# A change to a kernel

A Trainium2 kernel in raw Bass for eight cores. Each change is traced through the code before it is run; then its result is given, and at the end why.

## The inputs

From the reference program:

~~~python
D_MODEL = 2048
BATCH = 1
SEQ = 256
DEPTH = 1
GRID_W = 64
NA_HEADS = 16
NA_HEAD_DIM = 64
NA_WIDTH = NA_HEADS * NA_HEAD_DIM
NA_WIN_R = 8
NA_WIN_C = 16
GLA_HEADS = 4
GLA_DK = D_MODEL // (2 * GLA_HEADS)
GLA_DV = D_MODEL // GLA_HEADS
GLA_K = GLA_HEADS * GLA_DK
GLA_V = GLA_HEADS * GLA_DV
GLA_GATE_RANK = 16
GLA_TAU = 16.0
GLA_CHUNK = 64
PEER_HEADS = 8
PEER_NKEYS = 128
PEER_N = PEER_NKEYS * PEER_NKEYS
PEER_DKEY = 256
PEER_TOPK = 16
PEER_BLOCK = 128
PLE_DIM = 256
LN_EPS = 1e-5
DEEPNORM_ALPHA = (2.0 * DEPTH) ** 0.25
DEEPNORM_BETA = (8.0 * DEPTH) ** -0.25
IN_SPLITS = (NA_WIDTH, NA_WIDTH, NA_WIDTH, GLA_K, GLA_K, GLA_V, GLA_V, GLA_GATE_RANK, GLA_GATE_RANK, D_MODEL, D_MODEL)
IN_WIDTH = sum(IN_SPLITS)
IN_SPLIT_POINTS = tuple(int(c) for c in np.cumsum(IN_SPLITS)[:-1])
kernel_name = 'hybrid_natten_gla_peer_encoder'
_drawn_inputs = setup_inputs
def setup_inputs(seed: int = 0) -> dict:
    key = jax.random.key(seed)
    ks = jax.random.split(key, 25)
    def nrm(k, shape, scale):
        return jax.random.normal(k, shape, jnp.float32) * scale
    L, D = DEPTH, D_MODEL
    return {
        'x': nrm(ks[0], (BATCH, SEQ, D), 1.0),
        'p': nrm(ks[1], (L, BATCH, SEQ, PLE_DIM), 1.0),
        'ln_emb_g': 1.0 + nrm(ks[2], (D,), 0.02),
        'ln_emb_b': nrm(ks[3], (D,), 0.02),
        'w_in': nrm(ks[4], (L, D, IN_WIDTH), D ** -0.5),
        'b_in': nrm(ks[5], (L, IN_WIDTH), 0.01),
        'na_rpb': nrm(ks[6], (L, NA_HEADS, 2 * NA_WIN_R - 1, 2 * NA_WIN_C - 1), 0.1),
        'gla_gk_up_f': nrm(ks[7], (L, GLA_GATE_RANK, GLA_K), GLA_GATE_RANK ** -0.5),
        'gla_gk_bias_f': nrm(ks[8], (L, GLA_K), 0.01),
        'gla_gk_up_b': nrm(ks[9], (L, GLA_GATE_RANK, GLA_K), GLA_GATE_RANK ** -0.5),
        'gla_gk_bias_b': nrm(ks[10], (L, GLA_K), 0.01),
        'gla_norm_g': 1.0 + nrm(ks[11], (L, GLA_DV), 0.02),
        'w_proj_a': nrm(ks[12], (L, NA_WIDTH, D), NA_WIDTH ** -0.5),
        'w_proj_b': nrm(ks[13], (L, GLA_V, D), GLA_V ** -0.5),
        'w_out': nrm(ks[14], (L, D, D), DEEPNORM_BETA * D ** -0.5),
        'ln_a_g': 1.0 + nrm(ks[15], (L, D), 0.02),
        'ln_a_b': nrm(ks[16], (L, D), 0.02),
        'peer_wq': nrm(ks[17], (L, D, PEER_HEADS * PEER_DKEY), D ** -0.5),
        'peer_sub_keys': nrm(ks[18], (L, PEER_HEADS, 2, PEER_NKEYS, PEER_DKEY // 2), (PEER_DKEY // 2) ** -0.5),
        'peer_u': nrm(ks[19], (L, PEER_N, D), D ** -0.5),
        'peer_v': nrm(ks[20], (L, PEER_N, D), DEEPNORM_BETA),
        'w_ple': nrm(ks[21], (L, PLE_DIM, D), DEEPNORM_BETA * PLE_DIM ** -0.5),
        'w_ple_gate': nrm(ks[22], (L, D, D), D ** -0.5),
        'ln_b_g': 1.0 + nrm(ks[23], (L, D), 0.02),
        'ln_b_b': nrm(ks[24], (L, D), 0.02),
    }
def setup_inputs(seed=0):
    import zlib
    import numpy as np
    out = dict(_drawn_inputs(seed))
    spreads = {}
    factors = {'b_in': 2.969,
     'na_rpb': 2.956,
     'gla_gk_bias_f': 8.0,
     'gla_gk_bias_b': 8.0,
     'gla_norm_g': 3.68,
     'ln_b_g': 2.88,
     'ln_b_b': 2.837}
    for name, (base, spread) in spreads.items():
        noise = np.random.default_rng([zlib.crc32(name.encode()), seed]).standard_normal(out[name].shape)
        drawn = base * np.exp(spread * noise) if base else spread * noise
        out[name] = jnp.asarray(drawn.astype(out[name].dtype))
    for name, factor in factors.items():
        out[name] = (out[name] * factor).astype(out[name].dtype)
    return out
~~~

## The kernel

This version passes the check below. Parts that the changes do not touch are left out, as marked.

~~~python
from contextlib import ExitStack
import concourse.bass as bass
from concourse import mybir
CORES = 8
P = 128
D = 2048
T = 256
OWN = T // CORES
KC = D // P
FOLD = P // OWN
FW = D // FOLD
BLOCKS = T // P
# ... lines 13 to 15 left out
GLA_K = GLA_HEADS * DK
KB = GLA_K // P
PEER_HEADS, NKEYS, TOPK = 8, 128, 16
HP = 2 * PEER_HEADS
SLOTS = PEER_HEADS * TOPK * OWN // P
# ... lines 21 to 37 left out
RING = 9
# ... lines 39 to 43 left out
TILES_OF = {"gq": 8, "nq": 8, "gk": 8, "nk": 8, "nv": 8, "gg": KC, "ga": KC, "gb": KC, "gv": KC, "pa": NA_W // P,
# ... lines 45 to 48 left out
def _stream():
    lights = [(m, k) for m in SPREAD for k in range(TILES_OF[m])]
    heavies = [(m, k) for m in HEAVY for k in range(TILES_OF[m])]
    order, done, share = [], 0, 0
# ... lines 53 to 60 left out
STREAM = _stream()
AT = {tile: n for n, tile in enumerate(STREAM)}
DONE = {m: AT[m, n - 1] + 1 for m, n in TILES_OF.items()}
GATHERS = len(STREAM)
ROWS_RING = 6
# ... lines 66 to 71 stand in the diff
SHORT = (["gq_t", "nq_t", "att", "att_t", "h_own", "row_sums"] +
         [f"att_h{n}" for n in range(KC // 4)] +
         ["norm", "na_s0", "na_s1", "na_p0", "na_p1", "o_t", "na_out", "na_out_t", "m_t", "a_sum", "a_var", "h2_t"] +
         [f"rows{n}" for n in range(FOLD)] +
         ["pq_t", "key_scores", "b_sum", "b_var"])
SHORT_AT = {name: n for n, name in enumerate(SHORT)}
FOLDED = ["a_g", "a_b", "b_g", "b_b", "norm", "gg", "ga", "gb", "gv", "q"]
K_IDENT = 0
K_GROUP = K_IDENT + P
K_SAME = K_GROUP + P
K_TOKEN = K_SAME + P
# ... lines 83 to 89 stand in the diff
V_NV = V_NK + KB
V_RANK = V_NV + KB
V_COLS = V_RANK + 1
class Line:
    def __init__(self, eng, sem, nop=False):
        self.eng, self.sem, self.n, self.nop = eng, sem, 0, nop
    def step(self, ins):
        self.n += 1
        ins.then_inc(self.sem, 1)
        self.eng.wait_ge(self.sem, self.n)
        if self.nop:
            self.eng.nop(nofuse=True)
def encoder_layer(nc, x_in, consts, vectors, folded, na_bias, w_in, w_rank, decay_up,
                  w_proj_a, w_proj_b, w_out, p_t, w_ple, peer_wq, keys, w_ple_gate, peer_u, peer_v, out):
    F32, U32, BF16 = mybir.dt.float32, mybir.dt.uint32, mybir.dt.bfloat16
    ALU, ACT, AX = mybir.AluOpType, mybir.ActivationFunctionType, mybir.AxisListType
    with ExitStack() as ctx:
        def sb(name, cols, dt=F32):
            return ctx.enter_context(nc.sbuf_tensor(name, [P, cols], dt))
        def sem(name):
            return ctx.enter_context(nc.semaphore(name))
        ring = sb("weight_ring", RING * TILE)
        const = sb("constants", K_COLS)
# ... lines 113 to 116 left out
        logs = sb("decay_logs", 2 * BLOCKS * GLA_K)
# ... lines 118 to 134 left out
        tmp = sb("folded_tmp", FW)
        cur = sb("folded_sum", FW)
        h2 = sb("h2_own", FW)
        rest = sb("residual2", FW)
        t_a = sb("transposed_a", FW)
        t_b = sb("transposed_b", FW)
# ... lines 141 to 147 stand in the diff
        ln_shift = sb("norm_shift", 1)
        small = sb("small", 32)
# ... lines 150 to 158 stand in the diff
        pair_p = sb("pair_pos", 2 * TOPK, U32)
        ranks = sb("pair_ranks", 4 * TOPK, U32)
        logs_abs = decay[:, 0:2 * BLOCKS * GLA_K]
        att_h = decay[:, 0:KC * P]
        na_v = logs[:, 0:NA_W + FAR_V]
# ... lines 164 to 166 left out
        rows = xn[:, D:2 * D]
# ... lines 168 to 178 left out
        row_of = decay[:, 0:D].bitcast(BF16)
        col_of = logs[:, 0:D].bitcast(BF16)
# ... lines 181 to 190 stand in the diff
        ident = const[:, K_IDENT:K_IDENT + P]
        same = const[:, K_SAME:K_SAME + P]
        group = const[:, K_GROUP:K_GROUP + P]
# ... lines 194 to 200 stand in the diff
            return m.unsqueeze(2).to_broadcast([P, BLOCKS, GLA_HEADS, OWN])
        def near_of(k):
            return logs[:, k * P:(k + 1) * P]
# ... lines 204 to 210 left out
        def folded_table(name, a=0, b=FW):
            n = FOLDED.index(name)
            return 32 * (n % 4), n // 4 * FW + a, n // 4 * FW + b
        def column(at):
            return vec[:, at:at + 1]
        def slot(pos, a=0, b=TILE, p0=0, p1=P):
# ... lines 217 to 223 stand in the diff
            return homes[rows_place(n)][:, a:b]
        def rows_count(n):
            return sum(rows_place(i) == rows_place(n) for i in range(n + 1))
        landed = [sem(f"tile_landed_{n}") for n in range(RING)]
        gathered = [sem(f"rows_gathered_{n}") for n in range(V_RING)]
        x_landed = [sem(f"x_landed_{n}") for n in range(2 * BLOCKS)]
        ident_landed, fold_landed, tables_landed, own_landed, keys_landed = (sem(n) for n in (
            "ident_landed", "folded_landed", "tables_landed", "own_landed", "keys_landed"))
        tile_used, hidden_done, rows_used = sem("tile_used"), sem("hidden_done"), sem("rows_used")
        consts_set = sem("consts_set")
        dve_line, act_line, top_line = sem("dve_line"), sem("act_line"), sem("top_line")
        emb_var, emb_std, emb_shift = sem("emb_var"), sem("emb_std"), sem("emb_shift")
        normed = [sem("normed_0"), sem("normed_1")]
        turned, feat_act, feat_dve = sem("x_turned"), sem("features_act"), sem("features_dve")
        rank_taken, z_min, z_abs = (sem(n) for n in ("rank_taken", "z_min", "z_abs"))
        log_done, logs_ready, decayed = sem("log_done"), sem("logs_ready"), sem("decayed")
        logs_scanned, exponents_ready, decay_taken = sem("logs_scanned"), sem("exponents_ready"), sem("decay_taken")
        same_run_set, near_ready = sem("same_run_set"), sem("near_ready")
        short_done = sem("short_done")
        short_taken = [sem("short_taken_6"), sem("short_taken_7")]
        light_taken = [sem("light_taken_4"), sem("light_taken_5")]
        heavy_act, heavy_dve = sem("all_tokens_taken_act"), sem("all_tokens_taken_dve")
        att_ready, sums_ready, shift_ready = sem("att_ready"), sem("row_sums_ready"), sem("att_shift_ready")
        gg_sig, a_sig, b_sig, rms_done = (sem(n) for n in ("gla_gate_sig", "sig_a_ready", "sig_b_ready", "rms_done"))
        na_max, na_exp, na_probs = sem("na_max"), sem("na_exp"), sem("na_probs")
        gains_done = sem("gains_done")
        merged, ln_square, h2_ready, out_ready = (sem(n) for n in (
            "merged", "ln_square", "h2_ready", "out_ready"))
        ple_sig, rest_ready, gates_shifted, gates_exp = (sem(n) for n in (
            "ple_sig", "residual2_ready", "gates_shifted", "gates_exp"))
        experts_ready, gelu_done, weights_ready = sem("experts_ready"), sem("gelu_done"), sem("expert_weights_ready")
        picks_coded, counted, held_ready, held_turned = (sem(n) for n in (
            "picks_coded", "experts_counted", "experts_held", "held_turned"))
        held_taken, picks_turned, picks_taken, ranked = (sem(n) for n in (
# ... lines 258 to 265 stand in the diff
        def wait_short(eng, name):
            eng.wait_ge(short_done, SHORT_AT[name] + 1)
        def wait_short_taken(eng, name):
            n = SHORT_AT[name]
            eng.wait_ge(short_taken[n % 2], n // 2 + 1)
        def wait_light_taken(eng, m):
            n = LIGHT_AT[m]
            eng.wait_ge(light_taken[n % 2], n // 2 + 1)
# ... lines 274 to 282 left out
        def _(sp):
# ... lines 284 to 292 left out
            for tt in range(BLOCKS):
                for half in range(2):
                    a = tt * D + half * (D // 2)
                    sp.dma_start(xn[:, a:a + D // 2],
                                 x_in[2 * tt + half]).then_inc(x_landed[2 * tt + half], 16)
            sp.dma_start(const[:, 0:K_SAME], consts[:, 0:K_SAME]).then_inc(ident_landed, 16)
            sp.dma_start(vec[:], vectors).then_inc(ident_landed, 16)
            for r in range(4):
                sp.dma_start(fold[32 * r:32 * r + FOLD, :], folded[r]).then_inc(fold_landed, 16)
            for pos, (m, k) in enumerate(STREAM):
                if (m, k) == ("up", 0):
                    sp.dma_start(const[:, K_SAME:K_COLS], consts[:, K_SAME:K_COLS]).then_inc(tables_landed, 16)
                if pos >= RING:
                    sp.wait_ge(tile_used, pos - RING + 1)
                dst, src = source(m, k)
                sp.dma_start(dst, src).then_inc(landed[pos % RING], 16)
            sp.wait_ge(out_ready, 1)
            sp.dma_start(out, tmp[:]).then_inc(out_stored, 16)
            sp.wait_ge(out_stored, 16)
        @block.gpsimd
        def _(pool):
            pool.wait_ge(tile_used, AT["gk", 0])
# ... lines 315 to 321 left out
                pool.tensor_copy(near_of(k).rearrange("p (r c) -> p r c", c=OWN), h[:, :, 0:OWN]).then_inc(near_ready, 1)
                pool.tensor_copy(far_of(k).rearrange("p (r c) -> p r c", c=NEAR_COLS - OWN), h[:, :, OWN:NEAR_COLS]).then_inc(near_ready, 1)
# ... lines 324 to 360 stand in the diff
                return pe.matmul(dst, lhs, rhs, start=start, stop=stop, skip_group_check=True)
            def spread(dst, name, a=0, b=FW, stop=True):
                p, a, b = folded_table(name, a, b)
                return mm(dst, group[p:p + FOLD, :], fold[p:p + FOLD, a:b], True, stop)
            def arrive(pos):
                pe.wait_ge(landed[pos % RING], 16 * (pos // RING + 1))
# ... lines 367 to 378 left out
            def low_rank():
# ... lines 380 to 385 left out
                ins.then_inc(tile_used, 1)
            def expand(d):
# ... lines 388 to 397 left out
                ins.then_inc(tile_used, 1)
            def own_columns(c):
                return lambda k: h_t[:, k * T:k * T + OWN]
            def blocks_of(t):
                return lambda c: lambda k: t[:, k % 4 * P + k // 4 * OWN:k % 4 * P + (k // 4 + 1) * OWN]
# ... lines 403 to 559 left out
                wait_short_taken(pe, "na_out")
                turn("na_out_t", nq, 2)
            def final_gains():
# ... lines 563 to 569 stand in the diff
                return t[:, a + n * P:a + (n + 1) * P]
            def count_experts():
                pe.wait_ge(picks_coded, 1)
                for t in range(OWN):
# ... lines 574 to 579 stand in the diff
                    for t in range(4):
                        ins = mm(bank(1 + n % 3, t * P, (t + 1) * P), by_token(row_of, 4 * n + t), ident_b, True, True)
                    ins.then_inc(picks_turned, 1)
            def rank_experts():
                pe.wait_ge(held_ready, 1)
                mm(bank(0, P, 2 * P), held, ident_b, True, True).then_inc(held_turned, 1)
                pe.wait_ge(held_taken, 1)
                mm(bank(0, 2 * P, 3 * P), held_t, above, True, False)
                mm(bank(0, 2 * P, 3 * P), above, total, False, True).then_inc(ranked, 1)
            def look_up():
                pe.wait_ge(ranks_split, 1)
                pe.wait_ge(picks_taken, OWN // 4)
                for n in range(OWN // 4):
                    if n >= 3:
                        pe.wait_ge(lookup_taken, n - 2)
                    for t in range(4):
                        dst = bank(1 + n % 3, t * P, (t + 1) * P)
# ... lines 597 to 615 stand in the diff
            def norm_sums(x, m, n):
                wait_light_taken(pe, m)
# ... lines 618 to 620 left out
            def repeat_rows(c):
# ... lines 622 to 624 left out
                mm(bank(short_bank(name)), same[r, :], h2[r, :], True, True).then_inc(short_done, 1)
            def key_scores():
                wait_short_taken(pe, "pq_t")
# ... lines 628 to 648 left out
            after = {n: [] for n in range(len(STREAM))}
            first = AT["up", 1] + 6
            after[first + 2 * KB].append(gq_turned)
            after[first + 2 * KB + 1].append(nq_turned)
            first = AT["gk", 7] + 8
# ... lines 654 to 660 left out
            first = AT["nk", 7] + 3
# ... lines 662 to 664 left out
            first = AT["nv", 7] + 2
            after[first + 2].append(na_values)
            after[first + 3].append(na_out_turned)
            after[first + 4].append(final_gains)
            for c in range(FOLD):
# ... lines 670 to 680 stand in the diff
                         "pa": (lambda c: lambda k: y_t[:, k * OWN:(k + 1) * OWN], None),
                         "pb": (blocks_of(t_a), None), "wo": (blocks_of(t_b), None),
                         "wq": (blocks_of(t_a), None), "pg": (blocks_of(t_a), None),
                         "ple": (lambda c: lambda k: p_own[:, k * OWN:(k + 1) * OWN], None)}
            for pos, (m, k) in enumerate(STREAM):
# ... lines 686 to 709 left out
                elif m in HEAVY:
                    heavy(m, k)
                else:
                    lhs, table = weight_of[m]
                    light(m, k, lhs, table)
# ... lines 715 to 728 stand in the diff
        def _(act):
            line = Line(act, act_line)
            def taken(name, ins):
                ins.then_inc(short_taken[SHORT_AT[name] % 2], 1)
            def copy_short(name, dst, a=0, b=FW):
# ... lines 734 to 751 left out
            act.wait_ge(tile_used, AT["rank", 0] + 1)
# ... lines 753 to 756 left out
            half = BLOCKS * GLA_K
            for d in range(2):
                act.wait_ge(z_min, d + 1)
                act.activation(logs_abs[:, d * half:(d + 1) * half], ps[:, 0:half], ACT.Abs).then_inc(z_abs, 1)
# ... lines 761 to 768 left out
            def take_light(m, dst, func, scale=1.0, width=FW):
                act.wait_ge(tile_used, DONE[m])
# ... lines 771 to 788 left out
            def take_heavy(m, at, dst, step, tokens):
                act.wait_ge(tile_used, DONE[m])
# ... lines 791 to 796 left out
            take_light("gg", tmp[:], ACT.Sigmoid).then_inc(gg_sig, 1)
# ... lines 798 to 813 left out
            act.wait_ge(tile_used, DONE["gv"])
# ... lines 815 to 817 left out
            act.wait_ge(tile_used, DONE["nv"])
            act.activation(na_v[:, 0:FW], bank(0), ACT.Copy).then_inc(heavy_act, 1)
            copy_short("m_t", t_b[:])
            def norm_spread(x):
                name = f"{x}_var"
                wait_short_taken(act, f"{x}_sum")
                act.activation(tmp[:], cur[:], ACT.Square, bias=small[:, 1:2], accum_out=small[:, 2:3]).then_inc(ln_square, 1)
# ... lines 825 to 830 stand in the diff
                copy_short(f"rows{c}", rows[:, c * FW:(c + 1) * FW])
            act.wait_ge(h2_ready, 1)
            light_out("wq", take_light("wq", tmp[:], ACT.Copy))
            copy_short("pq_t", t_b[:])
            copy_short("key_scores", scores)
            act.wait_ge(gates_shifted, 1)
            act.activation(gate[:], gate[:], ACT.Exp).then_inc(gates_exp, 1)
            for n in range(OWN // 4):
                act.wait_ge(picks_turned, n + 1)
                act.activation(row_t[:, n * FW:(n + 1) * FW], bank(1 + n % 3), ACT.Copy).then_inc(picks_taken, 1)
# ... lines 841 to 853 stand in the diff
        def _(dve):
            line = Line(dve, dve_line)
# ... lines 856 to 864 left out
            for tt in range(BLOCKS):
# ... lines 866 to 874 left out
                if tt == 0:
                    dve.wait_ge(emb_var, 1)
                    dve.scalar_tensor_tensor(out=ln_shift[:], in0=ln_mv[:, 0:1], scalar=-1.0, in1=ln_sd[:, 1:2],
                                             op0=ALU.mult, op1=ALU.mult).then_inc(emb_shift, 1)
                else:
                    dve.wait_ge(emb_var, 2)
                    v = xn[:, tt * D:(tt + 1) * D]
                    dve.tensor_scalar(v, v, ln_mv[:, 2 * tt:2 * tt + 1], ln_sd[:, 2 * tt + 1:2 * tt + 2],
                                      ALU.subtract, ALU.mult).then_inc(normed[1], 1)
# ... lines 884 to 890 left out
            half = BLOCKS * GLA_K
            for d in range(2):
                dve.wait_ge(tile_used, AT["up", d] + 1)
                dve.tensor_scalar(logs[:, d * half:(d + 1) * half], ps[:, 0:half], 0.0, None, ALU.min).then_inc(z_min, 1)
            dve.wait_ge(z_min, 2)
            for d in range(2):
                dve.wait_ge(log_done, d + 1)
                v = logs[:, d * half:(d + 1) * half]
                dve.tensor_tensor(v, v, logs_abs[:, d * half:(d + 1) * half], ALU.subtract).then_inc(logs_ready, 1)
            dve.wait_ge(same_run_set, 1)
            for d in range(2):
                dve.wait_ge(logs_ready, d + 1)
                v = logs[:, d * half:(d + 1) * half]
                dve.tensor_tensor_scan(v, k_t[:], v, 0.0, ALU.mult, ALU.add).then_inc(logs_scanned, 1)
# ... lines 905 to 1052 left out
            wait_short_taken(dve, "key_scores")
# ... lines 1054 to 1085 left out
            dve.scalar_tensor_tensor(out=experts[:], in0=row_col[:, 0:2 * TOPK], scalar=float(NKEYS),
                                     in1=row_col[:, 2 * TOPK:4 * TOPK], op0=ALU.mult, op1=ALU.add).then_inc(experts_ready, 1)
# ... lines 1088 to 1092 left out
            def spread_by(x, n):
                return x.unsqueeze(2).to_broadcast([P, OWN, n])
            def along(x, n):
                return x.unsqueeze(1).to_broadcast([P, OWN, n])
            def by_token(t, n):
                return t.rearrange("p (t n) -> p t n", n=n)
            def code_picks():
# ... lines 1100 to 1118 stand in the diff
                dve.tensor_copy(rank_hi, rank_u[:, 2 * P:3 * P]).then_inc(ranks_split, 1)
            def take_ranks(n):
                dve.wait_ge(looked_up, n + 1)
                if n >= 4:
                    dve.wait_ge(lookup_taken, n - 3)
                for t in range(4):
                    at = 4 * n + t
                    ins = dve.scalar_tensor_tensor(out=looked[:, at % 16 * P:(at % 16 + 1) * P], in0=bank(1 + n % 3, t * P, (t + 1) * P), scalar=1.0,
# ... lines 1127 to 1164 stand in the diff
                wait_light_taken(dve, "pg")
                dve.wait_ge(tile_used, DONE["ple"])
                line.step(dve.tensor_tensor(rest[:], sig_a[:], bank(LIGHT_BANK["ple"]), ALU.mult))
# ... lines 1168 to 1197 stand in the diff
            layer_norm("b", 2, 2, 3, tmp, out_ready)
def _own_tokens(core):
    import numpy as np
    first = core * OWN
    down = first % GRID_W >= GRID_W // 2
    order = (first + OWN - 1 - np.arange(T) if down else first + np.arange(T)) % T
# ... lines 1204 to 1208 left out
def _constants(core):
    import numpy as np
    own, order, _, down = _own_tokens(core)
# ... lines 1212 to 1214 left out
    c[:, K_SAME:K_SAME + P] = p % OWN == q % OWN
    c[:, K_GROUP:K_GROUP + P] = p % 32 == q // OWN
# ... lines 1217 to 1222 stand in the diff
        seen.reshape(2, BLOCKS, P, OWN).transpose(2, 0, 1, 3).reshape(P, -1))
    return c
def _shared(a):
# ... lines 1226 to 1234 left out
    tiles = []
    for m, at in IN_COLS.items():
        rows = D // TILES_OF[m] // P
# ... lines 1238 to 1244 left out
def _of_core(a, core):
    import numpy as np
    own, order, near, down = _own_tokens(core)
# ... lines 1248 to 1294 left out
~~~

## The check

Each version is built for the chip and then run in the instruction-level simulator with its race detector on. The run must end, and the outputs must be finite and agree with the reference within bounds. A version can fail by a data race, a semaphore race, a deadlock, NaN or inf, wrong values, a read of memory that it has not written, or a refusal by the build. The simulator fills memory that was never written with NaN and refuses most reads of bytes that still belong to an earlier tile.

## Change 1, to the kernel above

~~~diff
--- before.py
+++ after.py
@@ -66,6 +66,15 @@
 TURN = 9
 U_RING = 2 + ROWS_RING
 V_RING = U_RING + (RING - ROWS_RING) + 2
+SHARED = 4
+ALL_TILES = SLOTS + SHARED
+def _rows_order(first, every):
+    order = list(range(SLOTS))
+    for k in range(SHARED):
+        order.insert(first + every * k, SLOTS + k)
+    return order
+U_ROWS = _rows_order(14, 3)
+V_ROWS = _rows_order(20, 2)
 LIGHT = SPREAD + LATE + ("y",)
 LIGHT_AT = {m: n for n, m in enumerate(LIGHT)}
 LIGHT_BANK = {m: 4 + n % 2 for n, m in enumerate(LIGHT)}
@@ -83,7 +92,8 @@
 K_MASK = K_TOKEN + OWN
 K_IOTA = K_MASK + 2 * BLOCKS * OWN
 K_PART = K_IOTA + P
-K_COLS = K_PART + 1
+K_TURN = K_PART + 1
+K_COLS = K_TURN + P
 V_GAIN, V_SHIFT = 0, KC
 V_GK = 2 * KC
 V_NK = V_GK + KB
@@ -141,7 +151,7 @@
         p_own = sb("p_t_own", PLE // P * OWN)
         ones = sb("ones", P)
         eps = sb("eps", 1)
-        w_sel = sb("expert_weight_sel", SLOTS * OWN)
+        w_sel = sb("expert_weight_sel", ALL_TILES * OWN)
         ln_st = sb("norm_stats", BLOCKS * 4 * 6)
         ln_mv = sb("norm_mean_var", 2 * BLOCKS)
         ln_sd = sb("norm_std", 2 * BLOCKS)
@@ -150,9 +160,10 @@
         hidden = sb("hidden", 3 * SLOTS)
         gate = sb("expert_gate", SLOTS)
         experts = sb("expert_index", SLOTS, U32)
-        experts_v = sb("expert_index_once", SLOTS, U32)
-        pick = sb("picks_by_token", 8 * OWN)
+        experts_once = sb("expert_index_once", ALL_TILES, U32)
+        pick = sb("picks_by_token", 10 * OWN)
         pick_u = sb("pick_ranks", 3 * OWN, U32)
+        rank_f = sb("rank_values", P)
         rank_u = sb("expert_ranks", 3 * P, U32)
         small_b = sb("rank_tables", 7 * P, BF16)
         top_i = sb("top_index", 4 * TOPK, U32)
@@ -181,10 +192,11 @@
         row_t = k_t[:, 0:D].bitcast(BF16)
         place_of = decay[:, 0:OWN * P]
         tile_of = logs[:, D:2 * D]
-        tile_w = logs[:, 0:OWN * SLOTS]
+        shared_t = logs[:, 0:D]
         looked = h_t[:, 0:OWN // 2 * P]
         held, held_t, total, above, ident_b, rank_hi, rank_lo = (small_b[:, n * P:(n + 1) * P] for n in range(7))
-        row_p, col_p, id_p, rank_p, tile_p, line_p, w_p, spare_p = (pick[:, n * OWN:(n + 1) * OWN] for n in range(8))
+        row_p, col_p, id_p, rank_p, tile_p, line_p, gate_p, code_p = (pick[:, n * OWN:(n + 1) * OWN] for n in range(8))
+        once_p = pick[:, 8 * OWN:10 * OWN]
         ps = ctx.enter_context(nc.psum_tensor("psum", [P, 8 * FW], F32))
         def bank(n, a=0, b=FW, p0=0, p1=P):
             return ps[p0:p1, n * FW + a:n * FW + b]
@@ -194,7 +206,8 @@
         token = const[:, K_TOKEN:K_TOKEN + OWN]
         iota = const[:, K_IOTA:K_IOTA + TOPK]
         iota_all = const[:, K_IOTA:K_IOTA + P]
-        iota_tile = const[:, K_IOTA:K_IOTA + SLOTS]
+        iota_tile = const[:, K_IOTA:K_IOTA + SHARED]
+        turn_groups = const[:, K_TURN:K_TURN + P]
         def mask(d):
             a = K_MASK + d * BLOCKS * OWN
             m = const[:, a:a + BLOCKS * OWN].rearrange("p (j i) -> p j i", j=BLOCKS)
@@ -217,7 +230,7 @@
             s = pos % RING * TILE
             return ring[p0:p1, s + a:s + b]
         def rows_place(n):
-            return n % U_RING if n < SLOTS else (U_RING + n - SLOTS) % V_RING
+            return n % U_RING if n < ALL_TILES else (U_RING + n - ALL_TILES) % V_RING
         def rows_slot(n, a=0, b=TILE):
             homes = ([xn[:, 0:D], h_t[:, D:2 * D]] + [slot(GATHERS + i) for i in range(ROWS_RING)] +
                      [slot(GATHERS + i) for i in range(ROWS_RING, RING)] + [k_t[:, 0:D], h_t[:, 0:D]])
@@ -258,8 +271,13 @@
             "held_taken", "picks_turned", "picks_taken", "experts_ranked"))
         ranks_split, looked_up, lookup_taken, placed = (sem(n) for n in (
             "ranks_split", "ranks_looked_up", "lookup_taken", "picks_placed"))
-        listed, once_ready, weights_placed, weights_moved = (sem(n) for n in (
-            "experts_listed", "experts_once_ready", "weights_placed", "weights_moved"))
+        listed, once_ready, rows_coded, once_coded = (sem(n) for n in (
+            "experts_listed", "experts_once_ready", "pick_rows_coded", "once_coded"))
+        once_turned, shared_ready, shared_turned, shared_taken = (sem(n) for n in (
+            "once_turned", "shared_list_ready", "shared_turned", "shared_taken"))
+        shared_scored, shared_summed, shared_hidden, shared_gelu = (sem(n) for n in (
+            "shared_scored", "shared_summed", "shared_hidden", "shared_gelu"))
+        shared_weights = sem("shared_weights_ready")
         out_stored = sem("out_stored")
         def short_bank(name):
             return 6 + SHORT_AT[name] % 2
@@ -324,37 +342,44 @@
             wait_short(pool, f"att_h{KC // 4 - 1}")
             pool.dma_start(key_t, keys).then_inc(keys_landed, 16)
             pool.wait_ge(experts_ready, 1)
-            for n in range(2 * SLOTS):
-                g = n % SLOTS
-                if n < SLOTS:
-                    if n == 1:
-                        pool.wait_ge(picks_coded, 1)
-                    elif 2 <= n < U_RING:
-                        pool.wait_ge(tile_used, GATHERS + n - 2 - RING + 1)
-                    elif n >= U_RING:
-                        pool.wait_ge(hidden_done, n - U_RING + 1)
-                    pool.indirect_dma_start(
-                        out=rows_slot(n), out_offset=None, in_=peer_u,
-                        in_offset=bass.IndirectOffsetOnAxis(ap=experts[:, g:g + 1], axis=0),
-                    ).then_inc(gathered[rows_place(n)], 16)
-                    continue
-                if g == 0:
+            def index_of(r):
+                return experts[:, 0:1] if r == 0 else experts_once[:, r:r + 1]
+            def wait_u_done(n):
+                r = U_ROWS[n]
+                if r < SLOTS:
+                    pool.wait_ge(hidden_done, r + 1)
+                else:
+                    pool.wait_ge(shared_turned, 4 * (r - SLOTS + 1))
+            for n, r in enumerate(U_ROWS):
+                if n == 1:
                     pool.wait_ge(once_ready, 1)
-                if g < RING - ROWS_RING:
-                    pool.wait_ge(tile_used, GATHERS + ROWS_RING + g - RING + 1)
-                elif g == RING - ROWS_RING:
-                    pool.wait_ge(looked_up, OWN // 4)
-                elif g == RING - ROWS_RING + 1:
-                    pool.wait_ge(lookup_taken, OWN // 4)
-                elif g < V_RING:
-                    pool.wait_ge(hidden_done, SLOTS - V_RING + g + 1)
-                else:
-                    pool.wait_ge(rows_used, g - V_RING + 1)
+                if r == SLOTS:
+                    pool.wait_ge(shared_ready, 1)
+                if 2 <= n < U_RING:
+                    pool.wait_ge(tile_used, GATHERS + n - 2 - RING + 1)
+                elif n >= U_RING:
+                    wait_u_done(n - U_RING)
                 pool.indirect_dma_start(
-                    out=rows_slot(n), out_offset=None, in_=peer_v,
-                    in_offset=bass.IndirectOffsetOnAxis(ap=experts_v[:, g:g + 1], axis=0),
+                    out=rows_slot(n), out_offset=None, in_=peer_u,
+                    in_offset=bass.IndirectOffsetOnAxis(ap=index_of(r), axis=0),
                     bounds_check=NKEYS * NKEYS - 1, oob_is_err=False,
                 ).then_inc(gathered[rows_place(n)], 16)
+            for m, r in enumerate(V_ROWS):
+                if m < RING - ROWS_RING:
+                    pool.wait_ge(tile_used, GATHERS + ROWS_RING + m - RING + 1)
+                elif m == RING - ROWS_RING:
+                    pool.wait_ge(looked_up, OWN // 4)
+                elif m == RING - ROWS_RING + 1:
+                    pool.wait_ge(lookup_taken, OWN // 4)
+                elif m < V_RING:
+                    wait_u_done(max(n for n in range(ALL_TILES) if rows_place(n) == rows_place(ALL_TILES + m)))
+                else:
+                    pool.wait_ge(rows_used, m - V_RING + 1)
+                pool.indirect_dma_start(
+                    out=rows_slot(ALL_TILES + m), out_offset=None, in_=peer_v,
+                    in_offset=bass.IndirectOffsetOnAxis(ap=index_of(r), axis=0),
+                    bounds_check=NKEYS * NKEYS - 1, oob_is_err=False,
+                ).then_inc(gathered[rows_place(ALL_TILES + m)], 16)
         @block.tensor
         def _(pe):
             def mm(dst, lhs, rhs, start, stop):
@@ -563,7 +588,7 @@
                 spread(bank(0), "a_g")
                 spread(bank(1), "a_b").then_inc(gains_done, 1)
             def last_gains():
-                pe.wait_ge(lookup_taken, OWN // 4)
+                pe.wait_ge(shared_taken, 4 * SHARED)
                 spread(bank(2), "b_g")
                 spread(bank(3), "b_b").then_inc(gains_done, 1)
             def by_token(t, n, a=0):
@@ -574,6 +599,7 @@
                     ins = mm(bank(0, 0, P), by_token(row_of, t), by_token(col_of, t), t == 0, t == OWN - 1)
                 ins.then_inc(counted, 1)
             def turn_picks():
+                pe.wait_ge(rows_coded, 1)
                 for n in range(OWN // 4):
                     if n >= 3:
                         pe.wait_ge(picks_taken, n - 2)
@@ -597,19 +623,54 @@
                         mm(dst, by_token(row_t, 4 * n + t), rank_hi, True, False)
                         ins = mm(dst, by_token(row_t, 4 * n + t), rank_lo, False, True)
                     ins.then_inc(looked_up, 1)
-            def list_experts():
+            def turn_once():
+                pe.wait_ge(once_coded, 1)
+                mm(bank(0, 3 * P, 3 * P + 2 * OWN), turn_groups, once_p, True, True).then_inc(once_turned, 1)
+            def list_shared():
                 pe.wait_ge(placed, 1)
+                w = 3 * SHARED
                 for t in range(OWN):
-                    ins = mm(bank(0, 3 * P, 3 * P + 2 * SLOTS), by_token(place_of, t),
-                             tile_of[:, t * 2 * SLOTS:(t + 1) * 2 * SLOTS], t == 0, t == OWN - 1)
+                    ins = mm(bank(0, t * w, (t + 1) * w), by_token(place_of, t), tile_of[:, t * w:(t + 1) * w], True, True)
                 ins.then_inc(listed, 1)
-            def place_weights():
-                pe.wait_ge(weights_placed, 1)
-                for t in range(OWN):
-                    ins = mm(bank(0, t * SLOTS, (t + 1) * SLOTS), by_token(place_of, t),
-                             tile_w[:, t * SLOTS:(t + 1) * SLOTS], True, True)
-                    if t % 16 == 15:
-                        ins.then_inc(weights_moved, 1)
+            def turn_shared(j):
+                k, q = j // 4, j % 4
+                n = U_ROWS.index(SLOTS + k)
+                if q == 0:
+                    pe.wait_ge(gathered[rows_place(n)], 16 * rows_count(n))
+                if j >= 3:
+                    pe.wait_ge(shared_taken, j - 2)
+                for c in range(FOLD):
+                    ins = pe.transpose(bank(1 + j % 3, c * P, (c + 1) * P), rows_slot(n, (4 * q + c) * P, (4 * q + c + 1) * P),
+                                       ident)
+                ins.then_inc(shared_turned, 1)
+            def score_shared(j):
+                k, q = j // 4, j % 4
+                pe.wait_ge(shared_taken, j + 1)
+                if q == 0 and k >= 2:
+                    pe.wait_ge(shared_summed, k - 1)
+                for c in range(FOLD):
+                    a = (j % 4 * FOLD + c) * P
+                    ins = mm(bank(6 + k % 2, 0, P, OWN * c, OWN * (c + 1)), blocks_of(t_a)(c)(4 * q + c),
+                             shared_t[:, a:a + P], q == 0, q == 3)
+                ins.then_inc(shared_scored, 1)
+            def sum_shared(k):
+                pe.wait_ge(shared_summed, k + 1)
+                mm(bank(4, k * OWN, (k + 1) * OWN), tmp[:, k * P:(k + 1) * P], token, True,
+                   True).then_inc(shared_hidden, 1)
+            def hidden_of_shared():
+                wait_light_taken(pe, "pg")
+                wait_short_taken(pe, f"rows{FOLD - 1}")
+                wait_short_taken(pe, "pq_t")
+                wait_short_taken(pe, "key_scores")
+                pe.wait_ge(lookup_taken, OWN // 4)
+                for j in range(4 * SHARED + 2):
+                    if j < 4 * SHARED:
+                        turn_shared(j)
+                    if j >= 2:
+                        score_shared(j - 2)
+                    if j >= 6 and (j - 2) % 4 == 1:
+                        sum_shared((j - 2) // 4 - 1)
+                sum_shared(SHARED - 1)
             def add_groups(name, col):
                 short_free(pe, name)
                 mm(bank(short_bank(name), 0, 1), same, small[:, col:col + 1], True, True).then_inc(short_done, 1)
@@ -670,11 +731,11 @@
                 after[AT["wq", 2 + 2 * c]].append(lambda c=c: repeat_rows(c))
             after[AT["pg", 0]].append(pq_turned)
             after[AT["pg", 1]].append(key_scores)
-            after[AT["pg", 12]].append(count_experts)
-            after[AT["pg", 13]].append(turn_picks)
-            after[AT["pg", 14]].append(rank_experts)
-            after[AT["pg", 15]].append(look_up)
-            after[AT["ple", 1]] += [last_gains, list_experts]
+            after[AT["pg", 10]].append(turn_picks)
+            after[AT["pg", 11]] += [count_experts, rank_experts]
+            after[AT["pg", 12]].append(look_up)
+            after[AT["pg", 13]].append(turn_once)
+            after[AT["ple", 1]] += [list_shared, hidden_of_shared, last_gains]
             weight_of = {"gq": (own_columns, ("q", 0, 256)), "nq": (own_columns, ("q", 256, 512)),
                          "gg": (own_columns, ("gg",)), "ga": (own_columns, ("ga",)), "gb": (own_columns, ("gb",)),
                          "gv": (lambda c: lambda k: att_h[:, k * P + c * OWN:k * P + (c + 1) * OWN], ("gv",)),
@@ -715,14 +776,14 @@
                 for short in after[pos]:
                     short()
             wait_light_taken(pe, LIGHT[LIGHT_AT["y"] - 2])
-            place_weights()
-            pe.wait_ge(weights_ready, 2)
-            for g in range(SLOTS):
-                n = SLOTS + g
+            pe.wait_ge(weights_ready, 1)
+            pe.wait_ge(shared_weights, 1)
+            for m, r in enumerate(V_ROWS):
+                n = ALL_TILES + m
                 pe.wait_ge(gathered[rows_place(n)], 16 * rows_count(n))
                 for c in range(FOLD):
-                    ins = mm(bank(LIGHT_BANK["y"], 0, FW, OWN * c, OWN * (c + 1)), w_sel[:, g * OWN:(g + 1) * OWN],
-                             rows_slot(n, c * FW, (c + 1) * FW), g == 0, g == SLOTS - 1)
+                    ins = mm(bank(LIGHT_BANK["y"], 0, FW, OWN * c, OWN * (c + 1)), w_sel[:, r * OWN:(r + 1) * OWN],
+                             rows_slot(n, c * FW, (c + 1) * FW), m == 0, m == ALL_TILES - 1)
                 ins.then_inc(rows_used, 1)
             norm_sums("b", "y", 2)
         @block.scalar
@@ -825,6 +886,9 @@
                 wait_short(act, name)
                 ins = act.activation(small[:, 3:4], bank(short_bank(name), 0, 1), ACT.Sqrt, bias=eps[:], scale=1.0 / D)
                 taken(name, ins)
+            def sum_of_shared(k):
+                act.wait_ge(shared_scored, 4 * (k + 1))
+                act.activation(tmp[:, k * P:(k + 1) * P], bank(6 + k % 2, 0, P), ACT.Copy).then_inc(shared_summed, 1)
             norm_spread("a")
             copy_short("h2_t", t_a[:])
             for c in range(FOLD):
@@ -841,13 +905,19 @@
             act.wait_ge(held_turned, 1)
             act.activation(held_t, bank(0, P, 2 * P), ACT.Copy).then_inc(held_taken, 1)
             light_out("pg", take_light("pg", sig_a[:], ACT.Sigmoid))
-            for half in range(2):
-                a, b = half * SLOTS // 2, (half + 1) * SLOTS // 2
-                act.wait_ge(hidden_done, b)
-                act.activation(hidden[:, SLOTS + a:SLOTS + b], hidden[:, a:b], ACT.Gelu).then_inc(gelu_done, 1)
-            by_tile = w_sel[:].rearrange("p (g t) -> p t g", t=OWN)
-            act.wait_ge(weights_moved, 1)
-            act.activation(by_tile[:, 0:16], bank(0).rearrange("p (t g) -> p t g", g=SLOTS), ACT.Copy).then_inc(weights_ready, 1)
+            act.wait_ge(lookup_taken, OWN // 4)
+            for j in range(4 * SHARED):
+                act.wait_ge(shared_turned, j + 1)
+                if j >= 4:
+                    act.wait_ge(shared_scored, j - 3)
+                act.activation(shared_t[:, j % 4 * FW:(j % 4 + 1) * FW], bank(1 + j % 3), ACT.Copy).then_inc(shared_taken, 1)
+                if j >= 6 and j % 4 == 2:
+                    sum_of_shared(j // 4 - 1)
+            sum_of_shared(SHARED - 1)
+            act.wait_ge(shared_hidden, SHARED)
+            act.activation(cur[:, 0:SHARED * OWN], bank(4, 0, SHARED * OWN), ACT.Gelu).then_inc(shared_gelu, 1)
+            act.wait_ge(hidden_done, SLOTS)
+            act.activation(hidden[:, SLOTS:2 * SLOTS], hidden[:, 0:SLOTS], ACT.Gelu).then_inc(gelu_done, 1)
             act.activation(small[:, 24:25], eps[:], ACT.Sqrt)
             norm_spread("b")
         @block.vector
@@ -1100,19 +1170,26 @@
                 dve.tensor_copy(ident_b, ident)
                 dve.tensor_scalar(above, iota_all, const[:, K_PART:K_PART + 1], None, ALU.is_gt)
                 dve.transpose(row_p, row_col[:, 0:2 * TOPK])
+                dve.transpose(gate_p, gate[:])
                 line.step(dve.transpose(col_p, row_col[:, 2 * TOPK:4 * TOPK]))
+                line.step(dve.scalar_tensor_tensor(out=code_p, in0=token[:, 0:1].to_broadcast([P, OWN]), scalar=-4.0 * NKEYS,
+                                                   in1=row_p, op0=ALU.mult, op1=ALU.add))
                 dve.scalar_tensor_tensor(out=id_p, in0=row_p, scalar=float(NKEYS), in1=col_p, op0=ALU.mult, op1=ALU.add)
-                dve.tensor_tensor(by_token(row_of, P), along(iota_all, P), spread_by(row_p, P), ALU.is_equal)
+                dve.tensor_tensor(by_token(row_of, P), along(iota_all, P), spread_by(code_p, P),
+                                  ALU.is_equal).then_inc(rows_coded, 1)
                 dve.tensor_tensor(by_token(col_of, P), along(iota_all, P), spread_by(col_p, P),
                                   ALU.is_equal).then_inc(picks_coded, 1)
             def hold_experts():
                 dve.wait_ge(counted, 1)
-                line.step(dve.tensor_scalar(held, bank(0, 0, P), 1.0, None, ALU.min))
+                line.step(dve.tensor_scalar(held, bank(0, 0, P), 1.5, None, ALU.is_ge))
                 line.step(dve.tensor_reduce(small[:, 26:27], held, AX.X, ALU.add))
                 dve.tensor_scalar(total, ones[:], small[:, 26:27], None, ALU.mult).then_inc(held_ready, 1)
             def split_ranks():
                 dve.wait_ge(ranked, 1)
-                line.step(dve.tensor_copy(rank_u[:, 0:P], bank(0, 2 * P, 3 * P)))
+                line.step(dve.scalar_tensor_tensor(out=rank_f[:], in0=bank(0, 2 * P, 3 * P), scalar=1.0, in1=held, op0=ALU.add,
+                                                   op1=ALU.mult))
+                line.step(dve.scalar_tensor_tensor(out=rank_u[:, 0:P], in0=rank_f[:], scalar=SHARED * P + 0.5, in1=rank_f[:],
+                                                   op0=ALU.is_lt, op1=ALU.mult))
                 dve.tensor_scalar(rank_u[:, P:2 * P], rank_u[:, 0:P], SLOTS - 1, None, ALU.bitwise_and)
                 line.step(dve.tensor_scalar(rank_u[:, 2 * P:3 * P], rank_u[:, 0:P], (P - 1) * SLOTS, None, ALU.bitwise_and))
                 dve.tensor_copy(rank_lo, rank_u[:, P:2 * P])
@@ -1127,38 +1204,60 @@
                                                    in1=col_of[:, at * P:(at + 1) * P], op0=ALU.mult, op1=ALU.mult,
                                                    accum_out=rank_p[:, at:at + 1])
                 ins.then_inc(lookup_taken, 1)
+            def list_once():
+                dve.wait_ge(lookup_taken, OWN // 4)
+                line.step(dve.tensor_scalar(code_p, rank_p, 0.5, 4.0 * NKEYS * NKEYS, ALU.is_gt, ALU.mult))
+                dve.tensor_tensor(once_p[:, 0:OWN], code_p, id_p, ALU.add)
+                dve.scalar_tensor_tensor(out=once_p[:, OWN:2 * OWN], in0=rank_p, scalar=0.5, in1=gate_p, op0=ALU.is_lt,
+                                         op1=ALU.mult).then_inc(once_coded, 1)
+                dve.wait_ge(once_turned, 1)
+                line.step(dve.transpose(row_p, bank(0, 3 * P, 3 * P + OWN)))
+                dve.tensor_copy(experts_once[:, 0:SLOTS], row_p).then_inc(once_ready, 1)
+                dve.transpose(gate[:], bank(0, 3 * P + OWN, 3 * P + 2 * OWN))
             def split_places():
-                dve.wait_ge(lookup_taken, OWN // 4)
-                line.step(dve.tensor_copy(pick_u[:, 0:OWN], rank_p))
-                dve.tensor_scalar(pick_u[:, OWN:2 * OWN], pick_u[:, 0:OWN], SLOTS - 1, None, ALU.bitwise_and)
-                line.step(dve.tensor_scalar(pick_u[:, 2 * OWN:3 * OWN], pick_u[:, 0:OWN], 5, None, ALU.logical_shift_right))
+                line.step(dve.tensor_scalar(pick_u[:, 0:OWN], rank_p, SHARED - 1.0, None, ALU.add))
+                dve.tensor_scalar(pick_u[:, OWN:2 * OWN], pick_u[:, 0:OWN], SHARED - 1, None, ALU.bitwise_and)
+                line.step(dve.tensor_scalar(pick_u[:, 2 * OWN:3 * OWN], pick_u[:, 0:OWN], 2, None, ALU.logical_shift_right))
                 dve.tensor_copy(tile_p, pick_u[:, OWN:2 * OWN])
                 line.step(dve.tensor_copy(line_p, pick_u[:, 2 * OWN:3 * OWN]))
                 line.step(dve.scalar_tensor_tensor(out=pick_u[:, 2 * OWN:3 * OWN], in0=line_p, scalar=float(TURN), in1=tile_p,
                                                    op0=ALU.mult, op1=ALU.add))
                 line.step(dve.tensor_scalar(pick_u[:, 0:OWN], pick_u[:, 2 * OWN:3 * OWN], P - 1, None, ALU.bitwise_and))
-                line.step(dve.tensor_copy(line_p, pick_u[:, 0:OWN]))
-            tiles = by_token(tile_of, 2 * SLOTS)
+                dve.tensor_copy(line_p, pick_u[:, 0:OWN])
+                line.step(dve.tensor_scalar(code_p, rank_p, 0.5, 4.0 * SHARED, ALU.is_lt, ALU.mult))
+                line.step(dve.tensor_tensor(tile_p, tile_p, code_p, ALU.subtract))
+            tiles = tile_of[:, 0:OWN * 3 * SHARED].rearrange("p (t n) -> p t n", n=3 * SHARED)
             def code_tiles():
-                line.step(dve.tensor_tensor(tiles[:, :, SLOTS:2 * SLOTS], along(iota_tile, SLOTS), spread_by(tile_p, SLOTS),
+                line.step(dve.tensor_tensor(tiles[:, :, SHARED:2 * SHARED], along(iota_tile, SHARED), spread_by(tile_p, SHARED),
                                             ALU.is_equal))
-                dve.tensor_tensor(tiles[:, :, 0:SLOTS], tiles[:, :, SLOTS:2 * SLOTS], spread_by(id_p, SLOTS), ALU.mult)
+                dve.tensor_tensor(tiles[:, :, 0:SHARED], tiles[:, :, SHARED:2 * SHARED], spread_by(id_p, SHARED), ALU.mult)
+                dve.tensor_tensor(tiles[:, :, 2 * SHARED:3 * SHARED], tiles[:, :, SHARED:2 * SHARED], spread_by(gate_p, SHARED),
+                                  ALU.mult)
             def code_places(n):
                 t = slice(n * OWN // 2, (n + 1) * OWN // 2)
                 ins = dve.tensor_tensor(by_token(place_of, P)[:, t], along(iota_all, P)[:, t], spread_by(line_p, P)[:, t],
                                         ALU.is_equal)
                 if n == 1:
                     ins.then_inc(placed, 1)
+            by_tile = bank(0, 0, OWN * 3 * SHARED).rearrange("p (t n) -> p n t", n=3 * SHARED)
             def take_list():
                 dve.wait_ge(listed, 1)
-                ids, times = bank(0, 3 * P, 3 * P + SLOTS), bank(0, 3 * P + SLOTS, 3 * P + 2 * SLOTS)
-                line.step(dve.tensor_scalar(spare_p, times, 1.0, None, ALU.max))
-                line.step(dve.reciprocal(spare_p, spare_p))
-                line.step(dve.tensor_tensor(spare_p, spare_p, ids, ALU.mult))
-                line.step(dve.tensor_scalar(rank_p, times, 0.5, 4.0 * NKEYS * NKEYS, ALU.is_lt, ALU.mult))
-                dve.scalar_tensor_tensor(out=experts_v[:], in0=spare_p, scalar=0.25, in1=rank_p, op0=ALU.add,
-                                         op1=ALU.add).then_inc(once_ready, 1)
+                sums = pick[:, 0:2 * SHARED]
+                line.step(dve.tensor_reduce(sums, by_tile[:, 0:2 * SHARED], AX.X, ALU.add))
+                ids, times = sums[:, 0:SHARED], sums[:, SHARED:2 * SHARED]
+                spare, left = code_p[:, 0:SHARED], code_p[:, SHARED:2 * SHARED]
+                line.step(dve.tensor_scalar(spare, times, 1.0, None, ALU.max))
+                line.step(dve.reciprocal(spare, spare))
+                line.step(dve.tensor_tensor(spare, spare, ids, ALU.mult))
+                line.step(dve.tensor_scalar(left, times, 0.5, 4.0 * NKEYS * NKEYS, ALU.is_lt, ALU.mult))
+                dve.scalar_tensor_tensor(out=experts_once[:, SLOTS:ALL_TILES], in0=spare, scalar=0.25, in1=left, op0=ALU.add,
+                                         op1=ALU.add).then_inc(shared_ready, 1)
             code_picks()
+            hold_experts()
+            split_ranks()
+            for n in range(OWN // 4):
+                take_ranks(n)
+            list_once()
             wait_short_taken(dve, f"rows{FOLD - 2}")
             wait_short_taken(dve, f"rows{FOLD - 1}")
             def residual():
@@ -1168,30 +1267,28 @@
                 line.step(dve.scalar_tensor_tensor(out=rest[:], in0=h2[:], scalar=ALPHA, in1=rest[:], op0=ALU.mult,
                                                    op1=ALU.add))
             def expert_weights():
-                dve.wait_ge(gelu_done, 2)
+                dve.wait_ge(shared_gelu, 1)
+                dve.tensor_tensor(w_sel[:, SLOTS * OWN:].rearrange("p (n t) -> p n t", t=OWN),
+                                  cur[:, 0:SHARED * OWN].rearrange("p (n t) -> p n t", t=OWN),
+                                  by_tile[:, 2 * SHARED:3 * SHARED], ALU.mult).then_inc(shared_weights, 1)
+                dve.wait_ge(gelu_done, 1)
                 w = hidden[:, 2 * SLOTS:3 * SLOTS]
                 line.step(dve.tensor_tensor(w, hidden[:, SLOTS:2 * SLOTS], gate[:], ALU.mult))
-                line.step(dve.transpose(w_p, w))
-                dve.tensor_tensor(by_token(tile_w, SLOTS), tiles[:, :, SLOTS:2 * SLOTS], spread_by(w_p, SLOTS),
-                                  ALU.mult).then_inc(weights_placed, 1)
-                dve.wait_ge(weights_moved, 2)
-                dve.tensor_copy(w_sel[:].rearrange("p (g t) -> p t g", t=OWN)[:, 16:32],
-                                bank(1).rearrange("p (t g) -> p t g", g=SLOTS)).then_inc(weights_ready, 1)
+                dve.tensor_tensor(w_sel[:, 0:SLOTS * OWN].rearrange("p (g t) -> p g t", t=OWN), spread_by(w, OWN),
+                                  along(token, OWN), ALU.mult).then_inc(weights_ready, 1)
             def hidden_of(g):
-                dve.wait_ge(gathered[rows_place(g)], 16 * rows_count(g))
-                dve.scalar_tensor_tensor(out=rows_slot(g), in0=rows_slot(g), scalar=1.0, in1=rows, op0=ALU.mult, op1=ALU.mult,
+                n = U_ROWS.index(g)
+                dve.wait_ge(gathered[rows_place(n)], 16 * rows_count(n))
+                dve.scalar_tensor_tensor(out=rows_slot(n), in0=rows_slot(n), scalar=1.0, in1=rows, op0=ALU.mult, op1=ALU.mult,
                                          accum_out=hidden[:, g:g + 1]).then_inc(hidden_done, 1)
-            beside = {0: [hold_experts], 1: [split_ranks], 2: [lambda: take_ranks(0), lambda: take_ranks(1)],
-                      3: [lambda: take_ranks(2), lambda: take_ranks(3), lambda: take_ranks(4)],
-                      4: [lambda: take_ranks(5), lambda: take_ranks(6)], 5: [lambda: take_ranks(7), split_places],
-                      6: [code_tiles], 8: [lambda: code_places(0)], 10: [lambda: code_places(1)],
-                      16: [take_list], 18: [residual]}
+            beside = {0: [split_places, code_tiles], 1: [lambda: code_places(0)], 2: [lambda: code_places(1)],
+                      8: [take_list], 18: [residual]}
             for g in range(SLOTS):
                 hidden_of(g)
                 for work in beside.get(g, []):
                     work()
             expert_weights()
-            dve.wait_ge(rows_used, SLOTS)
+            dve.wait_ge(rows_used, ALL_TILES)
             ins = dve.scalar_tensor_tensor(out=cur[:], in0=rest[:], scalar=1.0, in1=bank(LIGHT_BANK["y"]),
                                            op0=ALU.mult, op1=ALU.add, accum_out=small[:, 0:1])
             light_out("y", ins)
@@ -1217,6 +1314,7 @@
     c[:, K_TOKEN:K_TOKEN + OWN] = p % OWN == np.arange(OWN)[None]
     c[:, K_IOTA:K_IOTA + P] = q
     c[:, K_PART] = np.arange(P)
+    c[:, K_TURN:K_TURN + P] = (p % 32 == q % 32) & (q // 32 == (p // 32 + p % 32) % FOLD)
     seen = np.stack([order[:, None] <= own[None], order[:, None] > own[None]])
     seen = seen[::-1] if down else seen
     c[:, K_MASK:K_MASK + 2 * BLOCKS * OWN] = (
~~~

### Trace

1. The diff, hunk by hunk.
   - Tile orders: `SHARED = 4`, `ALL_TILES` = 36, `U_ROWS`, `V_ROWS`.
   - `K_TURN` constants.
   - `w_sel`, `experts_once`, `pick` and `rank_f` grow or appear.
   - Views: `shared_t` on `logs[:, 0:D]`, `once_p`, `gate_p`, `code_p`, `turn_groups`.
   - `rows_place`, new semaphores.
   - Pool: both gather loops.
   - PE: `turn_once`, `list_shared`, `hidden_of_shared`, moved shorts, the y loop.
   - ACT: shared copies, sums, Gelu.
   - DVE: codes, `hold_experts`, `split_ranks`, `list_once`, places, list, weights.
   - Host: the `K_TURN` table.

2. Orders. `U_ROWS` has rows 32..35 at n = 14, 17, 20, 23; `V_ROWS` has them at 20, 22, 24, 26. `U_RING` is 2+6 = 8 and `V_RING` is 8+3+2 = 13. U tile 14 sits at place 6, 17 at place 1, 20 at 4, 23 at 7. V tile m sits at (8+m)%13: m=3 is `k_t`, m=4 is `h_t[:, 0:D]`, m=5..12 are places 0..7. Their last U tiles are n=32..35 and 28..31, all ordinary rows, so `wait_u_done` waits for `hidden_done` at the right row plus one.

3. Does reusing a U slot overwrite an unread tile? n=8 waits for `hidden_done` 1. n=22 waits for row 32, `shared_turned` 4, which PE raises after `turn_shared(3)`, the last reader of place 6. n=25 waits for row 33, `shared_turned` 8. Each reader waited for the earlier gather, so increments on one `gathered` semaphore never overlap. Closed.

4. Does the chain cycle? Gather 1 needs `once_ready`. DVE reaches it before `hidden_of(0)`, through `rows_coded`, `picks_coded`, `held_ready`, `ranks_split` and `once_coded`. PE meets these in the order turn, count, rank, look up, turn once, at pg 10 to 13. ACT copies picks before `held_t`, matching PE. Gather 14 needs `shared_ready` from g=8, whose rows come from n=8 or less. `listed` needs `placed`, set at g=2. No step needs a later gather.

5. PE/ACT loop by hand.
   - j=0..2 fill banks 1, 2, 3; j=3 waits for `shared_taken` 1. `score_shared(0)` runs at j=2 after `shared_taken` 1.
   - ACT j=4 waits for `shared_scored` 1, which comes at PE j=2.
   - At ACT j=6, the sum waits for `shared_scored` 4, given at PE j=5. PE j=7 sums k=0, waiting for `shared_summed` 1; ACT needed only turn 6, already issued.
   - Middle: `score_shared(8)` at PE j=10 waits for `shared_summed` 1.
   - Last: PE j=17 scores 15, ACT sums k=3, PE `sum_shared(3)` gives `shared_hidden` 4.
   
   The loop ends.

6. Do banks collide? Banks 1..3 start after `lookup_taken` 8. Banks 6 and 7 start after the rows, `pq_t` and `key_scores` copies are taken. Bank 6 is rewritten for k=2 only after ACT has summed k=0. Bank 4 takes the shared hidden values after `pg` is taken. The twelve matrices of `weight_of` put pg at 10, ple at 11 and y at 12, if their `LIGHT` order is the `weight_of` order; then ple is in bank 5, clear of `sum_shared` while DVE runs `residual`. The exact `SPREAD` and `LATE` lines are left out, but the retained wait on `LIGHT[LIGHT_AT["y"] - 2]` fits this. y starts after `shared_weights`, which follows the Gelu read of bank 4. `last_gains` waits for 16 copies before banks 2 and 3.

7. Bank 0: counts 0..127, turned 128..255, ranks 256..383, once 384..447, then `list_shared` writes 32·12 = 384 columns, 0..383. Each is a start-and-stop product or a finished group. The Trainium skill, on PSUM, says `first_mm` clears bits over the bank and not data, so older finished columns stay. DVE's earlier reads precede `placed`. Gate columns remain until `expert_weights`; no later PE write goes to bank 0.

8. Aliases. `shared_t` covers `col_of`; ACT waits for `lookup_taken` 8, after DVE's last read. `tile_of` is the other half of `logs`. `place_of` covers `row_of`, whose PE readers precede `looked_up` in PE order. `tmp` is rewritten by ACT after the `pq_t` transpose; `cur[:, 0:128]` is read by DVE before DVE rewrites it.

9. Is slot 0 right with `experts[:, 0:1]`? `token[:, 0:1]` is 1 on partitions 0, 32, 64, 96, so their row codes become negative and `row_of` is zero. Their rank is 0, their gate stays. `K_TURN` moves group b to (b+s)%4 for slot s; s=0 is unmoved. Token p%32 is kept, so `rows` and `w_sel` remain matched.

10. Ranks. Held means count at least 1.5. Rank is prefix plus one, kept below 512.5. 512 splits into 512 and 0, exact in bf16. In places, rank 1 gives 4: tile 0, k=1, line 9. Rank 512 gives 515: tile 3, k=128, line 1155 & 127 = 3. For one tile, k = 1..128 times 9 is distinct modulo 128. Rank 0 gives tile 3, minus 16 = -13, matching none.

11. Weights. Unshared picks keep their gate; shared ones get zero there, and their index gains 65536, out of bounds, so the slot keeps old data. Could that be NaN? Tile 0 fills all partitions of its place; other homes hold features, weights, one-hot words, products or routing values such as `row_col`. About five in-place products stay far below overflow. Zero weight then cancels them. The shared tile sums gates per token and expert, `by_tile[:, 2 * SHARED:3 * SHARED]`, times the Gelu.

12. Shared dot products: chunk 4q+c uses `t_a` columns c·128+q·32, accumulates over q in partitions 32c..32c+31, and `token` adds the four groups. All 16 chunks are covered once. Different c lie in different quadrants, so `start` at q=0 clears only its own.

13. DVE hazards. The skill's Vector page says DRAIN does not make a same-engine read-after-write safe. `code_p`, `rank_f`, `tile_p`, `row_p` and the sums are each stepped or signalled before reading; `line_p` is followed by two steps. `transpose(gate_p, gate[:])` reads gate after left-out lines 1088 to 1092; whether its last write is stepped cannot be told.

14. Operands: each new DVE instruction has at most one PSUM tensor; inputs start at partition 0. PSUM writes are fp32. New SBUF is 512+512+16+256+512 = 1808 bytes per partition; the total cannot be formed.

15. No printed line yields a fault. The riskiest access is the reuse of place 6 by gather 22, closed by `pool.wait_ge(shared_turned, 4 * (r - SLOTS + 1))`. The remaining doubt is the unseen gate write. The forecast is a pass.

Verdict before the run: it passes the check (chance of passing: 75 in 100).

### Result

The version passed the check.

## Why change 1 passed

A near version failed with a data race:

~~~text
PsumBankConflict: PSUM bank conflict (core 0): Activation READ(psum) and the earlier PE WRITE(psum) both use PSUM bank 4, partitions 0-31, and nothing orders them: the earlier instruction is PE instruction #1520 and engine Activation is only synchronized with PE instructions through #1511.
Prior Instruction I-2570 :  PE Matmult wait:S[shared_taken]>=6 out=[dt.float32@psum_set+2176:[[4096, 32], [1, 128]]] in=[dt.float32@decay_logs_set+512:[[4096, 128], [1, 128]], dt.float32@transposed_a_set+32:[[512, 128], [1, 32]]] start_tensor_calc=False stop_tensor_calc=False tile_size=(128, 32) tile_position=(0, 0) 
[cut]
~~~

From that version to this one:

~~~diff
--- before.py
+++ after.py
@@ -647,15 +647,20 @@
                 k, q = j // 4, j % 4
                 pe.wait_ge(shared_taken, j + 1)
+                if q == 0 and k >= 2:
+                    pe.wait_ge(shared_summed, k - 1)
                 for c in range(FOLD):
                     a = (j % 4 * FOLD + c) * P
-                    ins = mm(bank(4, k * P, (k + 1) * P, OWN * c, OWN * (c + 1)), blocks_of(t_a)(c)(4 * q + c),
+                    ins = mm(bank(6 + k % 2, 0, P, OWN * c, OWN * (c + 1)), blocks_of(t_a)(c)(4 * q + c),
                              shared_t[:, a:a + P], q == 0, q == 3)
                 ins.then_inc(shared_scored, 1)
             def sum_shared(k):
                 pe.wait_ge(shared_summed, k + 1)
-                mm(bank(0, 3 * P + k * OWN, 3 * P + (k + 1) * OWN), tmp[:, k * P:(k + 1) * P], token, True,
+                mm(bank(4, k * OWN, (k + 1) * OWN), tmp[:, k * P:(k + 1) * P], token, True,
                    True).then_inc(shared_hidden, 1)
             def hidden_of_shared():
                 wait_light_taken(pe, "pg")
+                wait_short_taken(pe, f"rows{FOLD - 1}")
+                wait_short_taken(pe, "pq_t")
+                wait_short_taken(pe, "key_scores")
                 pe.wait_ge(lookup_taken, OWN // 4)
                 for j in range(4 * SHARED + 2):
@@ -884,5 +889,5 @@
             def sum_of_shared(k):
                 act.wait_ge(shared_scored, 4 * (k + 1))
-                act.activation(tmp[:, k * P:(k + 1) * P], bank(4, k * P, (k + 1) * P), ACT.Copy).then_inc(shared_summed, 1)
+                act.activation(tmp[:, k * P:(k + 1) * P], bank(6 + k % 2, 0, P), ACT.Copy).then_inc(shared_summed, 1)
             norm_spread("a")
             copy_short("h2_t", t_a[:])
@@ -911,5 +916,5 @@
             sum_of_shared(SHARED - 1)
             act.wait_ge(shared_hidden, SHARED)
-            act.activation(cur[:, 0:SHARED * OWN], bank(0, 3 * P, 3 * P + SHARED * OWN), ACT.Gelu).then_inc(shared_gelu, 1)
+            act.activation(cur[:, 0:SHARED * OWN], bank(4, 0, SHARED * OWN), ACT.Gelu).then_inc(shared_gelu, 1)
             act.wait_ge(hidden_done, SLOTS)
             act.activation(hidden[:, SLOTS:2 * SLOTS], hidden[:, 0:SLOTS], ACT.Gelu).then_inc(gelu_done, 1)
~~~

The change could most easily have broken in PSUM, where PE scores shared tile k+1 while ACT copies the sums of tile k. In the near version every tile's score went to `bank(4, k * P, (k + 1) * P, ...)`, and ACT read `bank(4, k * P, (k + 1) * P)`. The columns were disjoint, but the bank and the partitions were the same. The message shows this pair: a PE Matmult into bank 4, partitions 0-31, waiting for `shared_taken` at 6, which is `score_shared(5)` of tile 1. ACT's read itself waited for `shared_scored` 4, the end of tile 0; ACT had also waited for `shared_turned` 7, which PE gives before `score_shared(5)` too. The PSUM skill page gives the rule: two engines may not use one bank and quadrant at once, whatever the columns.

Here the scores alternate with `bank(6 + k % 2, 0, P, ...)`, so tile 1 is in bank 7 while ACT reads bank 6. Tile 2 returns to bank 6 only after `pe.wait_ge(shared_summed, k - 1)`, which waits for 1. The three added `wait_short_taken` lines free banks 6 and 7 from the short products. `sum_shared` moves to bank 4; ACT reads it only after `shared_hidden` reaches 4, when all four products are done.

The trace in hindsight. The forecast was right. Steps 5 and 6 decided it: the first runs the handshakes, and the second puts the scores in banks 6 and 7 and closes the return to bank 6 by ACT's sum of tile 0.

The sum in step 14 holds: `w_sel` and `K_TURN` add 512 each, `experts_once` 16, `pick` 2·32·4 = 256 and `rank_f` 128·4 = 512, which makes 1808.

Step 6 rested on left-out `SPREAD` and `LATE` lines, and step 13 left the gate write open. The pass settles both for the simulator. Harm from the near version's overlap on a chip is not run.

To carry over. When one engine fills PSUM tile by tile while another drains it, check the bank and quadrant of each overlapping pair, since disjoint columns do not separate them, and find the wait that covers the bank's reuse.
